# One trunk layer: convolution, pooling, two attention mixers and gated feed-forward

A Trainium2 kernel in Tile, and a series of changes to it. Each change is traced through the code, then its result is given.

The kernel keeps most activations feature-major in SBUF and streams the packed weights `wall` chunk by chunk; ScalarE and VectorE split each chunk into a rounded part `hi` and a remainder `lo`, four buffers each. TensorE accumulates each product in PSUM banks. In the feature-major blocks before the tail, the main product is in one half of a bank and the correction products in the other, and `halves` adds the two; `block_tm` and the tail add all three products in the same columns. The smaller mixer work is written as generators in `tasks` and `others`, and `side` advances them by a few yields after weight chunks of `block_fm` and `block_tm`, so the yield counts fix the order in which their instructions are emitted. Short-lived tiles rotate through tags such as "k4" (seven slots) and "ar" (two slots). Dependencies tracked on tiles order reads and writes across engines, and a new tile of a tag whose slots are all held waits until one of the holders has had its last access.

## The inputs

The reference program's inputs, by name, type and shape:

~~~text
x: float32 [1, 256, 2048]
norm_mix_g: float32 [1, 2048]
w_in: float32 [1, 2048, 5140]
conv_w: float32 [1, 3, 1, 512]
pool_w: float32 [1, 4, 128, 128]
pool_scale: float32 [1, 512]
gla_w_decay: float32 [1, 16, 256]
gla_b_decay: float32 [1, 256]
gla_out_g: float32 [1, 128]
fox_q_g: float32 [1, 128]
fox_k_g: float32 [1, 128]
fox_b_f: float32 [1, 4]
w_out: float32 [1, 2048, 2048]
norm_ffn_g: float32 [1, 2048]
w_gate: float32 [1, 2048, 5632]
w_up: float32 [1, 2048, 5632]
w_down: float32 [1, 5632, 2048]
~~~

## The kernel

This version passes the check below.

~~~python
from contextlib import ExitStack
import numpy as np
import concourse.bass as bass
import concourse.tile as tile
from concourse import mybir
from concourse._compat import with_exitstack
F32 = mybir.dt.float32
BF16 = mybir.dt.bfloat16
F32R = mybir.dt.float32r
U8 = mybir.dt.uint8
AF = mybir.ActivationFunctionType
ALU = mybir.AluOpType
AX = mybir.AxisListType
P = 128
T = 256
D = 2048
KT = D // P
FF = 5632
FT = FF // P
EPS = 1e-6
LOOK = 3
AHEAD = 200
WARM = 10
LEVELS = (32, 16, 8, 4, 2, 1)
CB, CC, CH, PU = 0, 512, 1024, 1536
GQ, GK, GV, GG, GA = 2048, 2304, 2560, 3072, 3584
FQ, FK, FV, FGATE = 3600, 4112, 4624, 5136
P_G1, P_G2, P_CONV, P_PSC, P_BDEC, P_OUTG, P_FQG, P_FKG, P_BF = 0, 16, 32, 44, 48, 50, 51, 52, 53
NPAR = 54
C_ID, C_ONE, C_CAUS, C_RST, C_CNT, NCON = 0, 128, 384, 640, 896, 960
def shape_constants():
    c = np.zeros((P, NCON), np.float32)
    i = np.arange(P)
    s, t = i[:, None], i[None, :]
    c[:, C_ID:C_ID + P] = s == t
    c[:, C_ONE:C_ONE + T] = 1.0
    c[:, C_CAUS + P:C_CAUS + T] = np.where(t <= s, 0.0, -1e30)
    c[:, C_RST:C_RST + T] = (np.arange(T) % 64) != 0
    for g in range(4):
        n = 2 << g
        c[:, C_CNT + 16 * g:C_CNT + 16 * (g + 1)] = np.float32(1.0) / np.minimum(np.arange(16) + 1, n).astype(np.float32)
    m = [(s // (2 * h) == t // (2 * h)) & (s // h != t // h) for h in LEVELS]
    m.append((s < 64) & (t >= 64))
    return c, np.stack(m, axis=1).astype(np.float32)
@with_exitstack
def trunk_kernel(ctx: ExitStack, tc: tile.TileContext, a, out):
    nc = tc.nc
    V, S, PE = nc.vector, nc.scalar, nc.tensor
    keep = ctx.enter_context(tc.tile_pool(name="keep", bufs=1))
    wpool = ctx.enter_context(tc.tile_pool(name="wpool", bufs=4))
    ev = ctx.enter_context(tc.tile_pool(name="ev", bufs=2))
    psA = ctx.enter_context(tc.tile_pool(name="psA", bufs=6, space=bass.MemoryType.PSUM))
    psM = ctx.enter_context(tc.tile_pool(name="psM", bufs=2, space=bass.MemoryType.PSUM))
    def acc():
        return psA.tile([P, 512], F32, name="acc")
    def misc():
        return psM.tile([P, 512], F32, name="misc")
    xT = keep.tile([P, KT, T], F32, name="xT")
    par = keep.tile([P, NPAR], F32, name="par")
    con = keep.tile([P, NCON], F32, name="con")
    u = keep.tile([P, KT, 2, T], F32R, name="u")
    rb = keep.tile([P, T], F32, name="rb")
    rcol = keep.tile([P, 2], F32, name="rcol")
    mixer = ExitStack()
    mx = mixer.enter_context(tc.tile_pool(name="mx", bufs=1))
    k4 = mixer.enter_context(tc.tile_pool(name="k4", bufs=7))
    k2 = mixer.enter_context(tc.tile_pool(name="k2", bufs=2))
    msk = mx.tile([P, 7, P], U8, name="msk")
    wdec = mx.tile([16, T], F32, name="wdec")
    poolw = mx.tile([P, 4, P], F32, name="poolw")
    y = mx.tile([P, KT, 2, T], F32R, name="y")
    wsm = y[:, 0:4].rearrange("p a b t -> p (a b t)").rearrange("p (k c) -> p k c", k=KT)
    wsm_raw = k2.tile([P, KT, 20], F32, name="wsm_raw", tag="ar", bufs=2)
    ident = con[:, C_ID:C_ID + P]
    ones = con[:, C_ONE:C_ONE + P]
    staged = {}
    issued = [0]
    total = a["wall"].shape[0]
    def stage_through(n, ahead=AHEAD, parts=1):
        while issued[0] <= min(n, total - 1):
            i = issued[0]
            raw = wpool.tile([P, 1024], F32, name="raw", bufs=4)
            hi = wpool.tile([P, 1024], F32R, name="hi")
            lo = wpool.tile([P, 1024], F32R, name="lo")
            with tc.high_priority(offset=ahead):
                for q in range(parts):
                    c = slice(q * 1024 // parts, (q + 1) * 1024 // parts)
                    nc.sync.dma_start(out=raw[:, c], in_=a["wall"][i][:, c])
                    S.copy(out=hi[:, c], in_=raw[:, c])
                    V.tensor_tensor(out=lo[:, c], in0=raw[:, c], in1=hi[:, c].bitcast(F32), op=ALU.subtract)
            staged[i] = (hi, lo)
            issued[0] += 1
    tasks, others = [], []
    used = [0]
    def side(n, queue=tasks):
        while n > 0 and queue:
            try:
                next(queue[0])
                n -= 1
            except StopIteration:
                queue.pop(0)
    def next_chunk():
        i = used[0]
        used[0] += 1
        stage_through(i + LOOK)
        return staged.pop(i)
    def block_fm(rhs, order, steps=0, tail=False):
        b = [acc(), acc()]
        n = len(order)
        for c0 in range(0, n, 4):
            hi, lo = next_chunk()
            hi = hi.rearrange("p (k c) -> p k c", k=4)
            lo = lo.rearrange("p (k c) -> p k c", k=4)
            for kk in range(4):
                k = order[c0 + kk]
                first, last = c0 + kk == 0, c0 + kk == n - 1
                if tail:
                    continue
                for m in range(2):
                    cs = slice(m * P, (m + 1) * P)
                    def whole():
                        PE.matmul(b[m], lhsT=hi[:, kk, cs], rhs=rhs[:, k], start=first, stop=last)
                    def rest():
                        PE.matmul(b[m][:, T:], lhsT=lo[:, kk, cs], rhs=rhs[:, k, 0], start=False, stop=False,
                                  skip_group_check=True)
                    for f in (whole, rest) if first else (rest, whole):
                        f()
            if tail:
                turns = [(kk, m) for kk in range(4) for m in range(2)]
                if c0 + 4 == n:
                    turns = [(kk, m) for m in range(2) for kk in range(4)]
                for kk, m in turns:
                    k = order[c0 + kk]
                    cs = slice(m * P, (m + 1) * P)
                    o = b[m][:, :T]
                    PE.matmul(o, lhsT=hi[:, kk, cs], rhs=rhs[:, k, 0], start=c0 + kk == 0, stop=False)
                    PE.matmul(o, lhsT=hi[:, kk, cs], rhs=rhs[:, k, 1], start=False, stop=False)
                    PE.matmul(o, lhsT=lo[:, kk, cs], rhs=rhs[:, k, 0], start=False, stop=c0 + kk == n - 1)
            side(steps)
            side(1, others)
        return b
    def block_lead():
        b = [acc(), acc()]
        for k0 in range(0, KT, 2):
            if k0 % 4 == 0:
                hi, lo = [v.rearrange("p (k c) -> p k c", k=4) for v in next_chunk()]
            def whole():
                for k in (k0, k0 + 1):
                    for m in range(2):
                        PE.matmul(b[m], lhsT=hi[:, k % 4, m * P:(m + 1) * P], rhs=u[:, k], start=k == 0,
                                  stop=k == KT - 1)
            def rest():
                for k in (k0, k0 + 1):
                    for m in range(2):
                        PE.matmul(b[m][:, T:], lhsT=lo[:, k % 4, m * P:(m + 1) * P], rhs=u[:, k, 0], start=False,
                                  stop=False, skip_group_check=True)
            end = k0 + 2 == KT
            for f in (rest, whole) if end else (whole, rest):
                f()
        return b
    def block_tm(steps=0):
        b = [acc(), acc()]
        for c0 in range(0, KT, 2):
            hi, lo = next_chunk()
            hi = hi.rearrange("p (k c) -> p k c", k=2)
            lo = lo.rearrange("p (k c) -> p k c", k=2)
            for kk in range(2):
                k = c0 + kk
                for t in range(2):
                    ts = slice(t * P, (t + 1) * P)
                    PE.matmul(b[t], lhsT=u[:, k, 0, ts], rhs=hi[:, kk], start=k == 0, stop=False)
                    PE.matmul(b[t], lhsT=u[:, k, 1, ts], rhs=hi[:, kk], start=False, stop=False)
                    PE.matmul(b[t], lhsT=u[:, k, 0, ts], rhs=lo[:, kk], start=False, stop=k == KT - 1)
            side(steps)
            side(1, others)
        return b
    def halves(bank):
        t1 = ev.tile([P, T], F32, name="t1")
        S.copy(out=t1, in_=bank[:, T:])
        t2 = ev.tile([P, T], F32, name="t2")
        V.tensor_tensor(out=t2, in0=bank[:, :T], in1=t1, op=ALU.add)
        return t2
    def split_into(dst, src):
        S.copy(out=dst[:, 0], in_=src)
        V.tensor_tensor(out=dst[:, 1], in0=src, in1=dst[:, 0].bitcast(F32), op=ALU.subtract)
    def split_scaled(dst, src, scale):
        S.activation(out=dst[:, 0], in_=src, func=AF.Copy, scale=scale)
        V.scalar_tensor_tensor(out=dst[:, 1], in0=src, scalar=scale, in1=dst[:, 0].bitcast(F32),
                               op0=ALU.mult, op1=ALU.subtract)
    def rsqrt_of(dst, src, pool, mul, n):
        v = pool.tile([P, n], F32, name=f"rs_v{n}")
        V.tensor_scalar(out=v, in0=src, scalar1=mul, scalar2=EPS, op0=ALU.mult, op1=ALU.add)
        r = pool.tile([P, n], F32, name=f"rs_r{n}")
        S.activation(out=r, in_=v, func=AF.Sqrt)
        V.reciprocal(out=r, in_=r)
        q = pool.tile([P, n], F32, name=f"rs_q{n}")
        V.tensor_tensor(out=q, in0=r, in1=r, op=ALU.mult)
        V.tensor_tensor(out=q, in0=q, in1=v, op=ALU.mult)
        V.tensor_scalar(out=q, in0=q, scalar1=-0.5, scalar2=1.5, op0=ALU.mult, op1=ALU.add)
        V.tensor_tensor(out=dst, in0=r, in1=q, op=ALU.mult)
    def token_rstd(sq):
        ps = misc()
        for t in range(2):
            PE.matmul(ps[:, t:t + 1], lhsT=sq[:, t * P:(t + 1) * P], rhs=con[:, C_ONE:C_ONE + 1], start=True, stop=True)
        rsqrt_of(rcol, ps[:, 0:2], ev, 1.0 / D, 2)
        yield
        yield
        ps2 = misc()
        for t in range(2):
            dg = ev.tile([P, P], F32, name="dg")
            V.tensor_scalar(out=dg, in0=ident, scalar1=rcol[:, t:t + 1], scalar2=None, op0=ALU.mult)
            PE.matmul(ps2[:, t * P:(t + 1) * P], lhsT=ones, rhs=dg, start=True, stop=True)
        S.copy(out=rb, in_=ps2[:, :T])
        yield
    first = tc.high_priority(offset=1000)
    first.__enter__()
    idle = k2.tile([P, 512], BF16, name="idle", tag="ee", bufs=1)
    V.memset(idle, 0.0)
    S.copy(out=rcol, in_=idle[:, 0:2])
    warm = misc()
    for i in range(WARM):
        PE.matmul(warm, lhsT=idle[:, 0:P], rhs=idle, start=True, stop=True)
    def split_u(k):
        g = par[:, P_G1 + k:P_G1 + k + 1]
        S.activation(out=u[:, k, 0], in_=xT[:, k], func=AF.Copy, scale=g)
        V.scalar_tensor_tensor(out=u[:, k, 1], in0=xT[:, k], scalar=g, in1=u[:, k, 0].bitcast(F32),
                               op0=ALU.mult, op1=ALU.subtract)
    nc.scalar.dma_start(out=par, in_=a["par"])
    V.memset(wsm.bitcast(F32), 0.0)
    for j in range(4):
        for h in (0, 2):
            ks = slice(4 * j + h, 4 * j + h + 2)
            nc.sync.dma_start(out=xT[:, ks], in_=a["xT"][:, ks])
            if h == 0:
                stage_through(j, 0, 2)
            split_u(4 * j + h)
            split_u(4 * j + h + 1)
    nc.sync.dma_start(out=wsm_raw, in_=a["wsm"])
    stage_through(4, 0)
    nc.sync.dma_start(out=con, in_=a["con"])
    stage_through(6, 0)
    nc.sync.dma_start(out=wdec, in_=a["wdec"])
    first.__exit__(None, None, None)
    sq = mx.tile([P, T], F32, name="sq")
    bs = acc()
    def first_norm():
        for j in range(4):
            part = k4.tile([P, 4, T], F32, name="sqp", tag="k4")
            S.activation(out=part, in_=xT[:, 4 * j:4 * j + 4], func=AF.Square)
            if j == 0:
                total_sq = part
            else:
                V.tensor_tensor(out=total_sq, in0=total_sq, in1=part, op=ALU.add)
            yield
        half = total_sq[:, 0:2]
        V.tensor_tensor(out=half, in0=half, in1=total_sq[:, 2:4], op=ALU.add)
        V.tensor_tensor(out=sq, in0=half[:, 0], in1=half[:, 1], op=ALU.add)
    def split_small():
        for c, w, s0 in ((0, 16, 0), (32, 4, 16)):
            S.copy(out=wsm[:, :, c:c + w], in_=wsm_raw[:, :, s0:s0 + w])
            V.tensor_tensor(out=wsm[:, :, 64 + c:64 + c + w], in0=wsm_raw[:, :, s0:s0 + w],
                            in1=wsm[:, :, c:c + w].bitcast(F32), op=ALU.subtract)
    def log_sigmoid(m, e, part, shape):
        S.activation(out=e, in_=e, func=AF.Exp, scale=-1.0)
        yield
        z = k2.tile(shape, F32, name="lsz", tag="qe", bufs=2)[part]
        V.tensor_scalar(out=z, in0=e, scalar1=2.0, scalar2=None, op0=ALU.add)
        w = k2.tile(shape, F32, name="lsw", tag="ke", bufs=2)[part]
        V.reciprocal(out=w, in_=z)
        yield
        yield
        yield
        yield
        V.tensor_tensor(out=z, in0=e, in1=w, op=ALU.mult)
        V.tensor_tensor(out=w, in0=z, in1=z, op=ALU.mult)
        yield
        V.tensor_scalar(out=e, in0=w, scalar1=1.0 / 13, scalar2=None, op0=ALU.mult)
        for c in (11, 9, 7, 5, 3):
            V.scalar_tensor_tensor(out=e, in0=e, scalar=1.0 / c, in1=w, op0=ALU.add, op1=ALU.mult)
            yield
        V.scalar_tensor_tensor(out=e, in0=e, scalar=1.0, in1=z, op0=ALU.add, op1=ALU.mult)
        V.scalar_tensor_tensor(out=m, in0=e, scalar=-2.0, in1=m, op0=ALU.mult, op1=ALU.add)
        yield
    gqT = k2.tile([P, 2, T], F32, name="gqT", bufs=1)
    gkT = k2.tile([P, 2, T], F32, name="gkT", bufs=1)
    cum = k2.tile([P, 2, T], F32, name="cum", bufs=1)
    pt = [k2.tile([P, 4, P], F32, name=f"pt{i}", bufs=1) for i in range(3)]
    fmin = mx.tile([36, T], F32, name="fmin")
    fe = fcum = mx.tile([36, T], F32, name="fe")
    fhl = [mx.tile([36, T], F32R, name=f"fhl{i}") for i in range(2)]
    sel = mx.tile([36, 512], F32R, name="sel")
    fcol = mx.tile([P, 2, 4], F32, name="fcol")
    fsel = slice(32, 36)
    def gates():
        t1 = k2.tile([36, 512], F32, name="sm1", tag="qe", bufs=2)
        S.copy(out=t1, in_=bs[64:100])
        t2 = k2.tile([36, 512], F32, name="sm2", tag="ke", bufs=2)
        V.tensor_tensor(out=t2, in0=bs[0:36], in1=t1, op=ALU.add)
        z = k2.tile([36, T], F32, name="smz", tag="qe", bufs=2)
        V.tensor_tensor(out=z, in0=t2[:, :T], in1=t2[:, T:], op=ALU.add)
        V.tensor_tensor(out=z, in0=z, in1=rb[0:36], op=ALU.mult)
        yield
        fs = slice(32, 36)
        bf = par[fs, P_BF:P_BF + 1]
        V.tensor_scalar(out=fmin[fs], in0=z[fs], scalar1=bf, scalar2=0.0, op0=ALU.add, op1=ALU.min)
        S.activation(out=fe[fs], in_=z[fs], func=AF.Abs, bias=bf)
        ps = misc()
        for f in range(2):
            PE.matmul(ps[:, f * T:(f + 1) * T], lhsT=wdec[:, f * P:(f + 1) * P], rhs=z[0:16], start=True, stop=True)
        m = k2.tile([P, 2, T], F32, name="gm", tag="ar", bufs=2)
        e = k2.tile([P, 2, T], F32, name="ge", tag="ee", bufs=1)
        for f in range(2):
            bd = par[:, P_BDEC + f:P_BDEC + f + 1]
            pf = ps[:, f * T:(f + 1) * T]
            V.tensor_scalar(out=m[:, f], in0=pf, scalar1=bd, scalar2=0.0, op0=ALU.add, op1=ALU.min)
            S.activation(out=e[:, f], in_=pf, func=AF.Abs, bias=bd)
        yield
        yield from log_sigmoid(m, e, slice(0, P), [P, 2, T])
        for f in range(2):
            V.tensor_tensor_scan(out=cum[:, f], data0=con[:, C_RST:C_RST + T], data1=m[:, f], initial=0.0,
                                 op0=ALU.mult, op1=ALU.add)
        yield
    def forget():
        fs = slice(32, 36)
        yield from log_sigmoid(fmin[fs], fe[fs], fs, [36, T])
        V.tensor_tensor_scan(out=fcum[fs], data0=con[fs, C_ONE:C_ONE + T], data1=fmin[fs], initial=0.0,
                             op0=ALU.mult, op1=ALU.add)
        V.tensor_scalar(out=sel[fs].rearrange("p (h q) -> p h q", h=4),
                        in0=ident[fs, 32:36, None].broadcast_to([4, 4, P]), scalar1=-1.0, scalar2=None, op0=ALU.mult)
        V.tensor_copy(out=fhl[0][fs], in_=fcum[fs])
        V.tensor_tensor(out=fhl[1][fs], in0=fcum[fs], in1=fhl[0][fs].bitcast(F32), op=ALU.subtract)
        yield
        yield
        ps = misc()
        for t in range(2):
            PE.transpose(out=ps[:, t * 4:t * 4 + 4], in_=fcum[fs, t * P:(t + 1) * P], identity=ident[fs, 32:36])
        V.tensor_copy(out=fcol.rearrange("p t h -> p (t h)"), in_=ps[:, 0:8])
        yield
    def scores(qe, ke, pairs):
        banks = [misc(), misc()]
        for n, (st, tt) in enumerate(pairs):
            for h in range(4):
                b = slice(64 * (h % 2), 64 * (h % 2) + 64)
                c = 2 * n + h // 2
                PE.matmul(banks[h % 2][:, c * P:(c + 1) * P], lhsT=ke[b, h // 2, st * P:(st + 1) * P],
                          rhs=qe[b, h // 2, tt * P:(tt + 1) * P], start=True, stop=True)
        return [x[:, :2 * len(pairs) * P].rearrange("p (c t) -> p c t", t=P) for x in banks]
    def gla():
        V.tensor_copy(out=msk, in_=msk_raw)
        a64 = None
        args = [(gqT, gkT)]
        for li in range(9):
            if li < 8:
                ar = k2.tile([P, 2, T], F32, name="ar", bufs=2)
                if li < 6:
                    h = LEVELS[li]
                    cv = cum.rearrange("p f (n two h) -> p (f n) two h", two=2, h=h)
                    av = ar.rearrange("p f (n two h) -> p (f n) two h", two=2, h=h)
                    ref = cv[:, :, 0, h - 1:h].broadcast_to([P, T // h, h])
                    V.tensor_tensor(out=av[:, :, 0], in0=ref, in1=cv[:, :, 0], op=ALU.subtract)
                    V.tensor_tensor(out=av[:, :, 1], in0=cv[:, :, 1], in1=ref, op=ALU.subtract)
                else:
                    cv = cum.rearrange("p f (c t) -> p f c t", c=4)
                    av = ar.rearrange("p f (c t) -> p f c t", c=4)
                    def last(c):
                        return cv[:, :, c, 63:64].broadcast_to([P, 2, 64])
                    if li == 6:
                        for c in (0, 2):
                            V.tensor_tensor(out=av[:, :, c], in0=last(c), in1=cv[:, :, c], op=ALU.subtract)
                            V.tensor_copy(out=av[:, :, c + 1], in_=cv[:, :, c + 1])
                        a64 = av
                    else:
                        V.tensor_tensor(out=av[:, :, 0], in0=a64[:, :, 0], in1=last(1), op=ALU.add)
                        V.tensor_tensor(out=av[:, :, 1], in0=last(1), in1=cv[:, :, 1], op=ALU.subtract)
                        V.tensor_copy(out=av[:, :, 2], in_=cv[:, :, 2])
                        V.tensor_tensor(out=av[:, :, 3], in0=cv[:, :, 3], in1=last(2), op=ALU.add)
                yield
                ee = k2.tile([P, 2, T], F32, name="ee", bufs=1)
                S.activation(out=ee, in_=ar, func=AF.Exp, scale=1.0 / 16)
                qe = k2.tile([P, 2, T], F32, name="qe", bufs=2)
                V.tensor_tensor(out=qe, in0=gqT, in1=ee, op=ALU.mult)
                yield
                ke = k2.tile([P, 2, T], F32, name="ke", bufs=2)
                V.tensor_tensor(out=ke, in0=gkT, in1=ee, op=ALU.mult)
                args.append((qe, ke))
                yield
            if li == 1:
                yield
                yield
            qa, ka = args.pop(0)
            if li < 8:
                for ps, dst in zip(scores(qa, ka, ((0, 0), (1, 1))), pt):
                    if li == 0:
                        V.tensor_tensor(out=dst, in0=ps, in1=ident[:, None, :].broadcast_to([P, 4, P]), op=ALU.mult)
                    else:
                        V.copy_predicated(out=dst, mask=msk[:, li - 1][:, None, :].broadcast_to([P, 4, P]), data=ps)
                    yield
            else:
                for ps, e in zip(scores(qa, ka, ((0, 1),)), range(2)):
                    S.copy(out=pt[2][:, 2 * e:2 * e + 2], in_=ps)
                yield
    def head_rstd(dst, src, n):
        s2 = k2.tile([P, n, P], F32, name="hsq", tag="ar", bufs=2)
        S.activation(out=s2, in_=src, func=AF.Square)
        V.tensor_reduce(out=dst, in_=s2, axis=AX.X, op=ALU.add)
    def gla_out(gv, sgg):
        ob = k4.tile([P, 2, 4, P], F32, name="ob", tag="k4")
        ss = mx.tile([P, 8], F32, name="gss")
        for t in range(2):
            ps = misc()
            for h in range(4):
                o = ps[:, h * P:(h + 1) * P]
                vs = slice(h * P, (h + 1) * P)
                if t == 0:
                    PE.matmul(o, lhsT=pt[h % 2][:, h // 2], rhs=gv[:, 0, vs], start=True, stop=True)
                else:
                    PE.matmul(o, lhsT=pt[2][:, 2 * (h % 2) + h // 2], rhs=gv[:, 0, vs], start=True, stop=False)
                    PE.matmul(o, lhsT=pt[h % 2][:, 2 + h // 2], rhs=gv[:, 1, vs], start=False, stop=True)
            S.copy(out=ob[:, t], in_=ps.rearrange("p (h v) -> p h v", h=4))
            head_rstd(ss[:, 4 * t:4 * t + 4], ob[:, t], 4)
            yield
        rs = mx.tile([P, 8], F32, name="grs")
        rsqrt_of(rs, ss, mx, 1.0 / P, 8)
        yield
        obv = ob.rearrange("p t h v -> p (t h) v")
        V.tensor_tensor(out=sgg, in0=sgg, in1=obv, op=ALU.mult)
        yield
        V.tensor_tensor(out=obv, in0=sgg, in1=rs[:, :, None].broadcast_to([P, 8, P]), op=ALU.mult)
        yield
        yield
        yield
        yield
        yield
        og = par[:, P_OUTG:P_OUTG + 1]
        for h in range(4):
            ps = misc()
            for t in range(2):
                PE.transpose(out=ps[:, t * P:(t + 1) * P], in_=ob[:, t, h], identity=ident)
            split_scaled(y[:, 8 + h], ps[:, :T], og)
            yield
    def fox_qk(qk, qkT):
        ss = mx.tile([P, 16], F32, name="fss")
        for i in range(4):
            head_rstd(ss[:, 4 * i:4 * i + 4], qk[i // 2][:, i % 2].rearrange("p (h d) -> p h d", h=4), 4)
            yield
        rs = mx.tile([P, 16], F32, name="frs")
        rsqrt_of(rs, ss, mx, 1.0 / P, 16)
        yield
        for i in range(2):
            qn = k4.tile([P, 8, P], F32, name="qn", tag="k4")
            V.tensor_tensor(out=qn, in0=qk[i].rearrange("p t (h d) -> p (t h) d", h=4),
                            in1=rs[:, 8 * i:8 * i + 8, None].broadcast_to([P, 8, P]), op=ALU.mult)
            yield
            yield
            yield
            qT = k4.tile([P, 4, T], F32, name="qT", tag="k4")
            g = par[:, P_FQG + i:P_FQG + i + 1]
            for h in range(4):
                ps = misc()
                for t in range(2):
                    PE.transpose(out=ps[:, t * P:(t + 1) * P], in_=qn[:, t * 4 + h], identity=ident)
                if i == 0:
                    V.tensor_scalar(out=qT[:, h], in0=ps[:, :T], scalar1=g, scalar2=float(P) ** -0.5,
                                    op0=ALU.mult, op1=ALU.mult)
                else:
                    S.activation(out=qT[:, h], in_=ps[:, :T], func=AF.Copy, scale=g)
                yield
            qkT.append(qT)
    def fox(qkT, fv):
        qT, kT = qkT
        mxv = mx.tile([P, 2, 4], F32, name="mxv")
        sm = mx.tile([P, 2, 4], F32, name="sm")
        fs = slice(32, 36)
        fb = k4.tile([P, 4, T], F32, name="fb", tag="k4")
        for e in range(2):
            ps = misc()
            for h in (2 * e, 2 * e + 1):
                for i in range(2):
                    PE.matmul(ps[:, (h % 2) * T:(h % 2 + 1) * T], lhsT=sel[fs, h * P:(h + 1) * P], rhs=fhl[i][fs],
                              start=i == 0, stop=i == 1)
            S.copy(out=fb[:, 2 * e:2 * e + 2], in_=ps.rearrange("p (h s) -> p h s", h=2))
            yield
        pr = []
        caus = con[:, None, C_CAUS + P:C_CAUS + T].broadcast_to([P, 4, P])
        for t in range(2):
            n = (t + 1) * P
            if t:
                lg = k4.tile([P, 4, n], F32, name="lg1", tag="k4")
            else:
                lg = k2.tile([P, 4, n], F32, name="lg0", tag="ke", bufs=2)
            V.tensor_tensor(out=lg[:, :, t * P:], in0=fb[:, :, t * P:n], in1=caus, op=ALU.add)
            if t:
                V.tensor_copy(out=lg[:, :, :P], in_=fb[:, :, :P])
            yield
            for h in range(4):
                ps = misc()
                PE.matmul(ps[:, :n], lhsT=qT[:, h, t * P:(t + 1) * P], rhs=kT[:, h, :n], start=True, stop=True)
                V.scalar_tensor_tensor(out=lg[:, h], in0=ps[:, :n], scalar=fcol[:, t, h:h + 1], in1=lg[:, h],
                                       op0=ALU.add, op1=ALU.add)
                yield
            V.tensor_reduce(out=mxv[:, t], in_=lg, axis=AX.X, op=ALU.max)
            yield
            yield
            V.tensor_tensor(out=lg, in0=lg, in1=mxv[:, t, :, None].broadcast_to([P, 4, n]), op=ALU.subtract)
            S.activation(out=lg, in_=lg, func=AF.Exp)
            yield
            yield
            V.tensor_reduce(out=sm[:, t], in_=lg, axis=AX.X, op=ALU.add)
            V.reciprocal(out=sm[:, t], in_=sm[:, t])
            yield
            yield
            V.tensor_tensor(out=lg, in0=lg, in1=sm[:, t, :, None].broadcast_to([P, 4, n]), op=ALU.mult)
            pr.append(lg)
            yield
            yield
        yield
        pT0 = k4.tile([P, 4, T], F32, name="pT0", tag="k4")
        pT1 = k2.tile([P, 4, P], F32, name="pT1", tag="qe", bufs=2)
        for h in range(5):
            if h < 4:
                ps = misc()
                PE.transpose(out=ps[:, 0:P], in_=pr[0][:, h], identity=ident)
                PE.transpose(out=ps[:, P:2 * P], in_=pr[1][:, h, 0:P], identity=ident)
                PE.transpose(out=ps[:, 2 * P:3 * P], in_=pr[1][:, h, P:], identity=ident)
                S.copy(out=pT0[:, h], in_=ps[:, :T])
                S.copy(out=pT1[:, h], in_=ps[:, T:T + P])
                yield
            if h:
                ps = misc()
                hs = slice((h - 1) * P, h * P)
                PE.matmul(ps[:, 0:T], lhsT=fv[:, 0, hs], rhs=pT0[:, h - 1], start=True, stop=False)
                PE.matmul(ps[:, P:T], lhsT=fv[:, 1, hs], rhs=pT1[:, h - 1], start=False, stop=True)
                split_into(y[:, 11 + h], ps[:, :T])
                yield
    def pool(pp):
        ps2 = [mx.tile([P, 16 + T], F32, name=f"psum{e}") for e in range(2)]
        for e in range(2):
            V.memset(ps2[e][:, 0:16], 0.0)
        for i in range(4):
            src = pp[:, i]
            for e in range(i + 1):
                s = ps2[e % 2]
                d = 1 << e
                V.tensor_tensor(out=s[:, 16:], in0=src[:, 16:], in1=src[:, 16 - d:16 + T - d], op=ALU.add)
                src = s
                if e % 2:
                    yield
            df = k2.tile([P, T], F32, name="df", tag="ar", bufs=2)
            V.scalar_tensor_tensor(out=df[:, 16:], in0=s[:, 32:], scalar=1.0 / (2 * d), in1=pp[:, i, 32:],
                                   op0=ALU.mult, op1=ALU.subtract)
            V.tensor_tensor(out=df[:, :16], in0=s[:, 16:32], in1=con[:, C_CNT + 16 * i:C_CNT + 16 * i + 16],
                            op=ALU.mult)
            V.tensor_tensor(out=df[:, :16], in0=df[:, :16], in1=pp[:, i, 16:32], op=ALU.subtract)
            yield
            yield
            ps = misc()
            PE.matmul(ps[:, :T], lhsT=poolw[:, i], rhs=df, start=True, stop=True)
            split_scaled(y[:, 4 + i], ps[:, :T], par[:, P_PSC + i:P_PSC + i + 1])
            yield
    every = list(range(KT))
    def fm(dst, steps, lead=False):
        b = block_lead() if lead else block_fm(u, every, steps)
        def finish():
            for m in range(2):
                V.tensor_tensor(out=dst[m], in0=halves(b[m]), in1=rb, op=ALU.mult)
        if lead:
            return finish
        finish()
    def tm(name, steps, func=AF.Copy):
        d = k4.tile([P, 2, 512], F32, name=name, tag="k4")
        b = block_tm(steps)
        for t in range(2):
            S.activation(out=d[:, t], in_=b[t], func=func, scale=rcol[:, t:t + 1])
        return d
    later = fm([gqT[:, m] for m in range(2)], 0, True)
    def finish_gq():
        yield from first_norm()
        split_small()
        yield from token_rstd(sq)
        later()
        V.tensor_scalar(out=gqT, in0=gqT, scalar1=0.125, scalar2=None, op0=ALU.mult)
        yield
    def small():
        for k in range(KT):
            PE.matmul(bs, lhsT=wsm[:, k], rhs=u[:, k], start=k == 0, stop=k == KT - 1)
        yield
    tasks.append(finish_gq())
    tasks.append(small())
    tasks.append(gates())
    fm([gkT[:, m] for m in range(2)], 2)
    msk_raw = k4.tile([P, 7, P], F32, name="msk_raw", tag="k4")
    nc.sync.dma_start(out=msk_raw, in_=a["msk"])
    tasks.append(gla())
    gv = tm("gv", 2)
    sgg = tm("sgg", 2, AF.Silu)
    tasks.append(gla_out(gv, sgg.rearrange("p t (h v) -> p (t h) v", h=4)))
    tasks.append(forget())
    fq = tm("fq", 2)
    fk = tm("fk", 3)
    qkT = []
    tasks.append(fox_qk((fq, fk), qkT))
    fv = tm("fv", 2)
    nc.sync.dma_start(out=poolw, in_=a["poolw"])
    tasks.append(fox(qkT, fv))
    pp = k4.tile([P, 4, 16 + T], F32, name="pp", tag="k4")
    V.memset(pp[:, :, 0:16], 0.0)
    for j in range(2):
        fm([pp[:, 2 * j + m, 16:] for m in range(2)], 2)
    others.append(pool(pp))
    cu = k4.tile([P, 4, 2 + T], F32, name="cu", tag="k4")
    V.memset(cu[:, :, 0:2], 0.0)
    for j in range(2):
        fm([cu[:, 2 * j + m, 2:] for m in range(2)], 2)
    for j in range(2):
        hb = k2.tile([P, 2, T], F32, name="hb", tag="ar", bufs=2)
        hb = [hb[:, m] for m in range(2)]
        fm(hb, 2)
        for m in range(2):
            V.tensor_tensor(out=cu[:, 2 * j + m, 2:], in0=cu[:, 2 * j + m, 2:], in1=hb[m], op=ALU.mult)
    cy = k4.tile([P, 4, T], F32, name="cy", tag="k4")
    def conv():
        for i in range(4):
            def wj(j):
                return par[:, P_CONV + 4 * j + i:P_CONV + 4 * j + i + 1]
            V.tensor_scalar(out=cy[:, i], in0=cu[:, i, 2:], scalar1=wj(2), scalar2=None, op0=ALU.mult)
            for j in range(2):
                V.scalar_tensor_tensor(out=cy[:, i], in0=cu[:, i, j:j + T], scalar=wj(j), in1=cy[:, i],
                                       op0=ALU.mult, op1=ALU.add)
                yield
    others.append(conv())
    for j in range(2):
        hb = k2.tile([P, 2, T], F32, name="hb", tag="ar", bufs=2)
        hb = [hb[:, m] for m in range(2)]
        fm(hb, 4)
        for m in range(2):
            i = 2 * j + m
            V.tensor_tensor(out=cy[:, i], in0=cy[:, i], in1=hb[m], op=ALU.mult)
            split_into(y[:, i], cy[:, i])
    side(10 ** 6)
    side(10 ** 6, others)
    order = list(range(8, 16)) + list(range(4, 8)) + list(range(4))
    for j in range(KT // 2):
        b = block_fm(y, order)
        for m in range(2):
            i = 2 * j + m
            t2 = halves(b[m])
            V.tensor_tensor(out=xT[:, i], in0=t2, in1=xT[:, i], op=ALU.add)
            split_scaled(u[:, i], xT[:, i], par[:, P_G2 + i:P_G2 + i + 1])
            s1 = k2.tile([P, T], F32, name="s1", tag="ar", bufs=2) if i else sq
            nc.gpsimd.tensor_tensor(out=s1, in0=xT[:, i], in1=xT[:, i], op=ALU.mult)
            if i:
                nc.gpsimd.tensor_tensor(out=sq, in0=sq, in1=s1, op=ALU.add)
    mixer.close()
    ffn = ctx.enter_context(tc.tile_pool(name="ffn", bufs=1))
    hT = ffn.tile([P, FT, 2, T], F32R, name="hT")
    def finish_h(j, b):
        gt = halves(b[0])
        V.tensor_tensor(out=gt, in0=gt, in1=rb, op=ALU.mult)
        S.activation(out=gt, in_=gt, func=AF.Silu)
        up = halves(b[1])
        V.tensor_tensor(out=up, in0=up, in1=rb, op=ALU.mult)
        V.tensor_tensor(out=up, in0=up, in1=gt, op=ALU.mult)
        split_into(hT[:, j], up)
        yield
    for j in range(FT):
        if j == 0:
            early = block_fm(u, every)
            tasks += [token_rstd(sq), finish_h(0, early)]
        else:
            tasks.append(finish_h(j, block_fm(u, every, 2)))
            if j > 1:
                side(10)
    side(10)
    for j in range(KT // 2):
        tail = j == KT // 2 - 1
        b = block_fm(hT, list(range(FT)), tail=tail)
        for m in range(2):
            i = 2 * j + m
            t2 = ev.tile([P, T], F32, name="t2") if tail else halves(b[m])
            V.tensor_tensor(out=t2, in0=b[m][:, :T] if tail else t2, in1=xT[:, i], op=ALU.add)
            nc.sync.dma_start(out=out[i * P:(i + 1) * P], in_=t2)
def pack_columns(w, groups, per):
    rows = w.shape[0]
    parts = []
    for cols in groups:
        v = np.concatenate([w[:, lo:hi] for lo, hi in cols], axis=1)
        v = v.reshape(rows // (per * P), per, P, v.shape[1]).transpose(0, 2, 1, 3)
        parts.append(v.reshape(v.shape[0], P, -1))
    return parts
def lay_out(inputs):
    f = {k: np.asarray(v) for k, v in inputs.items()}
    w_in, w_out, w_down = f["w_in"][0], f["w_out"][0], f["w_down"][0]
    w_gu = np.concatenate([f["w_gate"][0], f["w_up"][0]], axis=1)
    a = {}
    a["xT"] = f["x"][0].T.reshape(KT, P, T).transpose(1, 0, 2)
    par = np.zeros((P, NPAR), np.float32)
    par[:, P_G1:P_G1 + KT] = f["norm_mix_g"][0].reshape(KT, P).T
    par[:, P_G2:P_G2 + KT] = f["norm_ffn_g"][0].reshape(KT, P).T
    par[:, P_CONV:P_CONV + 12] = f["conv_w"][0].reshape(12, P).T
    par[:, P_PSC:P_PSC + 4] = f["pool_scale"][0].reshape(4, P).T
    par[:, P_BDEC:P_BDEC + 2] = f["gla_b_decay"][0].reshape(2, P).T
    par[:, P_OUTG] = f["gla_out_g"][0]
    par[:, P_FQG] = f["fox_q_g"][0]
    par[:, P_FKG] = f["fox_k_g"][0]
    par[32:36, P_BF] = f["fox_b_f"][0]
    a["par"] = par
    a["con"], a["msk"] = shape_constants()
    a["wdec"] = f["gla_w_decay"][0]
    a["poolw"] = f["pool_w"][0].transpose(1, 0, 2)
    small = np.concatenate([w_in[:, GA:GA + 16], w_in[:, FGATE:FGATE + 4]], axis=1)
    a["wsm"] = small.reshape(KT, P, 20).transpose(1, 0, 2)
    def wide(c0, n=1):
        return [[(c0 + 256 * i, c0 + 256 * (i + 1))] for i in range(n)]
    parts = pack_columns(w_in, wide(GQ) + wide(GK), 4)
    parts += pack_columns(w_in, [[(c, c + 512)] for c in (GV, GG, FQ, FK, FV)], 2)
    parts += pack_columns(w_in, wide(PU, 2) + wide(CC, 2) + wide(CH, 2) + wide(CB, 2), 4)
    rows = np.concatenate([w_out[1024:], w_out[512:1024], w_out[:512]], axis=0)
    parts += pack_columns(rows, wide(0, 8), 4)
    parts += pack_columns(w_gu, [[(j * P, (j + 1) * P), (FF + j * P, FF + (j + 1) * P)] for j in range(FT)], 4)
    parts += pack_columns(w_down, wide(0, 8), 4)
    a["wall"] = np.concatenate(parts, axis=0)
    return {k: np.ascontiguousarray(v) for k, v in a.items()}
def kernel(**inputs):
    import concourse.bacc as bacc
    from concourse.bass_utils import run_bass_kernel_spmd
    arrays = lay_out(inputs)
    nc = bacc.Bacc("TRN2", target_bir_lowering=False, num_devices=1)
    a = {k: nc.dram_tensor("in_" + k, v.shape, mybir.dt.from_np(v.dtype), kind="ExternalInput").ap()
         for k, v in arrays.items()}
    out = nc.dram_tensor("out_T", (D, T), F32, kind="ExternalOutput").ap()
    with tile.TileContext(nc) as tc:
        trunk_kernel(tc, a, out)
    r = run_bass_kernel_spmd(nc, [{"in_" + k: v for k, v in arrays.items()}], core_ids=[0])
    return np.ascontiguousarray(r.results[0]["out_T"].T)[None]
~~~

## The check

Each version is built for the chip and then run in the instruction-level simulator with its race detector on. The run must end, and the outputs must be finite and agree with the reference within bounds. A version can fail by a data race (a PSUM bank conflict among them), a semaphore race, a deadlock, NaN or inf, wrong values, a read of memory that it has not written, or a refusal by the build. The simulator fills memory that was never written with NaN and refuses most reads of bytes that still belong to an earlier tile. Tile gives a tile its slot at its first write; tiles of one tag take their slots in the order in which the code first writes them, while other ready work may be reordered; a deadlock over slots is found when the kernel is built.

## Change 1, to the kernel above

~~~diff
--- before.py
+++ after.py
@@ -98,6 +98,7 @@
                 next(queue[0])
                 n -= 1
             except StopIteration:
+                print('END', used[0], queue[0].__name__, len(queue)-1)
                 queue.pop(0)
     def next_chunk():
         i = used[0]
@@ -285,8 +286,9 @@
     gkT = k2.tile([P, 2, T], F32, name="gkT", bufs=1)
     cum = k2.tile([P, 2, T], F32, name="cum", bufs=1)
     pt = [k2.tile([P, 4, P], F32, name=f"pt{i}", bufs=1) for i in range(3)]
+    fcum = mx.tile([36, T], F32, name="fcum")
     fmin = mx.tile([36, T], F32, name="fmin")
-    fe = fcum = mx.tile([36, T], F32, name="fe")
+    fe = mx.tile([36, T], F32, name="fe")
     fhl = [mx.tile([36, T], F32R, name=f"fhl{i}") for i in range(2)]
     sel = mx.tile([36, 512], F32R, name="sel")
     fcol = mx.tile([P, 2, 4], F32, name="fcol")
@@ -533,30 +535,30 @@
                 split_into(y[:, 11 + h], ps[:, :T])
                 yield
     def pool(pp):
-        ps2 = [mx.tile([P, 16 + T], F32, name=f"psum{e}") for e in range(2)]
-        for e in range(2):
-            V.memset(ps2[e][:, 0:16], 0.0)
-        for i in range(4):
-            src = pp[:, i]
-            for e in range(i + 1):
-                s = ps2[e % 2]
-                d = 1 << e
-                V.tensor_tensor(out=s[:, 16:], in0=src[:, 16:], in1=src[:, 16 - d:16 + T - d], op=ALU.add)
+        src = pp
+        dfs = []
+        for i in range(5):
+            if i < 4:
+                s = k4.tile([P, 4, 16 + T], F32, name="ps", tag="k4")
+                d = 1 << i
+                V.memset(s[:, i:, 0:16], 0.0)
+                V.tensor_tensor(out=s[:, i:, 16:], in0=src[:, i:, 16:], in1=src[:, i:, 16 - d:16 + T - d],
+                                op=ALU.add)
+                yield
                 src = s
-                if e % 2:
-                    yield
-            df = k2.tile([P, T], F32, name="df", tag="ar", bufs=2)
-            V.scalar_tensor_tensor(out=df[:, 16:], in0=s[:, 32:], scalar=1.0 / (2 * d), in1=pp[:, i, 32:],
-                                   op0=ALU.mult, op1=ALU.subtract)
-            V.tensor_tensor(out=df[:, :16], in0=s[:, 16:32], in1=con[:, C_CNT + 16 * i:C_CNT + 16 * i + 16],
-                            op=ALU.mult)
-            V.tensor_tensor(out=df[:, :16], in0=df[:, :16], in1=pp[:, i, 16:32], op=ALU.subtract)
-            yield
-            yield
-            ps = misc()
-            PE.matmul(ps[:, :T], lhsT=poolw[:, i], rhs=df, start=True, stop=True)
-            split_scaled(y[:, 4 + i], ps[:, :T], par[:, P_PSC + i:P_PSC + i + 1])
-            yield
+                df = k2.tile([P, T], F32, name="df", tag="ar", bufs=2)
+                V.scalar_tensor_tensor(out=df[:, 16:], in0=s[:, i, 32:], scalar=1.0 / (2 * d), in1=pp[:, i, 32:],
+                                       op0=ALU.mult, op1=ALU.subtract)
+                V.tensor_tensor(out=df[:, :16], in0=s[:, i, 16:32], in1=con[:, C_CNT + 16 * i:C_CNT + 16 * i + 16],
+                                op=ALU.mult)
+                V.tensor_tensor(out=df[:, :16], in0=df[:, :16], in1=pp[:, i, 16:32], op=ALU.subtract)
+                dfs.append(df)
+                yield
+            if i:
+                ps = misc()
+                PE.matmul(ps[:, :T], lhsT=poolw[:, i - 1], rhs=dfs[i - 1], start=True, stop=True)
+                split_scaled(y[:, 3 + i], ps[:, :T], par[:, P_PSC + i - 1:P_PSC + i])
+                yield
     every = list(range(KT))
     def fm(dst, steps, lead=False):
         b = block_lead() if lead else block_fm(u, every, steps)
~~~

The change computes pool's window sums across all channel groups at once in new k4 tiles, defers each matmul by one step, gives fcum its own tile and adds a print. Two things are to be checked: whether every k4 tile gets a slot without waiting on work that waits for it, and whether each df keeps its "ar" slot until its matmul has read it.

The tag "k4" has seven slots. The tasks ahead of `fox` hold 8 + 1 + 15 + 43 + 13 + 15 + 19 = 114 yields, and 112 have run when `cu` is cleared. In the next chunk pool writes its first `s`. In the second chunk steps 115 and 116 write `fb`. In the third pool reaches `V.memset(s[:, i:, 0:16], 0.0)` for its second `s`. By then `fv`, `pp`, two `qT`, `cu`, the first `s` and `fb` fill all seven slots.

The first `s` goes free after the add that writes the second. `pp` is read by later `df` steps. `cu` is read by `conv`, queued behind pool, into `cy`. `fb` and both `qT` are read while `lg1` is filled, and `fv` beside `pT0`. `cy`, `lg1` and `pT0` are "k4" tiles first written after the second `s`, so every holder waits behind the tile that waits for a holder.

For "ar", each matmul but the last reads `dfs[i - 1]` after `df` i is written, so at most two are live in two slots. Pool's twelve yields end before `hb` is written. The circle over "k4" is the deadlock.

Verdict: it deadlocks.

Result: the version deadlocked.

~~~text
DeadlockException: Deadlock detected!
Tile ps_1854 (needed by I-1855, InstMemset from kernel.py::544) is waiting for a slot of tag 'k4' of pool 'k4' (bufs=7); all of that tag's slots are held by cu_1749, fb_1810, fv_1320, pp_1497, ps_1783, qT_1611, qT_1730.
Tile t2_2263 (needed by I-2264, InstTensorTensor from kernel.py::182) is waiting for a slot of tag 't2' (without tag= or offset=, a tile's tag is its name) of pool 'ev' (bufs=2); all of that tag's slots are held by t2_2147, t2_2152.
Tile t1_2409 (needed by I-2410, InstTensorCopy from kernel.py::180) is waiting for a slot of tag 't1' (without tag= or offset=, a tile's tag is its name) of pool 'ev' (bufs=2); all of that tag's slots are held by t1_2261, t1_2266.
[cut]
~~~

## Change 2, to the kernel above

~~~diff
--- before.py
+++ after.py
@@ -421,7 +421,8 @@
             yield
         rs = mx.tile([P, 8], F32, name="grs")
         rsqrt_of(rs, ss, mx, 1.0 / P, 8)
-        yield
+        for _ in range(8):
+            yield
         obv = ob.rearrange("p t h v -> p (t h) v")
         V.tensor_tensor(out=sgg, in0=sgg, in1=obv, op=ALU.mult)
         yield
@@ -445,7 +446,8 @@
             yield
         rs = mx.tile([P, 16], F32, name="frs")
         rsqrt_of(rs, ss, mx, 1.0 / P, 16)
-        yield
+        for _ in range(3):
+            yield
         for i in range(2):
             qn = k4.tile([P, 8, P], F32, name="qn", tag="k4")
             V.tensor_tensor(out=qn, in0=qk[i].rearrange("p t (h d) -> p (t h) d", h=4),
~~~

The change adds yields after rsqrt_of in gla_out and fox_qk, so their later steps and the tasks behind them are emitted later. Two things are to be checked: whether the shifted first-write order of the k4 tiles still lets each get one of seven slots, and whether the "ar" tiles hsq, df and hb still free their two slots in turn.

`gla_out` now has 20 yields and `fox_qk` 21, so they run at steps 68 to 87 and 103 to 123, and `fox` at 124 to 160. `gv` is last read at 69, `sgg` at 79, `ob` at 87, `fq` at 110 and `fk` at 117. When the first `qT` is written at 113, `fk`, `fv`, `pp`, `qn`, `cu` and it make six. The second `qn` and `qT` each replace a dead tile. At 139 `lg1` joins `fv`, `pp`, `cu`, two `qT` and `fb`: seven tiles for seven slots. `fb` dies in that step, both `qT` by 143, and pool last reads `pp` before `cy` is written after 148 and `pT0` at 153. No request finds every slot held.

For "ar", each `hsq` is written and reduced inside one step: 68, 69 and 103 to 106. Pool starts after step 114. Each `df` is read by its matmul before the next is written, and each `hb` is read by the multiplies straight after its block, so two slots suffice. `fox` ends within the 176 steps the blocks supply, and the yields alter no operand.

Verdict: it passes the check.

Result: the version passed the check.

## Change 3, to the kernel above

~~~diff
--- before.py
+++ after.py
@@ -140,24 +140,19 @@
             side(1, others)
         return b
     def block_lead():
-        b = [acc(), acc()]
-        for k0 in range(0, KT, 2):
-            if k0 % 4 == 0:
-                hi, lo = [v.rearrange("p (k c) -> p k c", k=4) for v in next_chunk()]
-            def whole():
-                for k in (k0, k0 + 1):
-                    for m in range(2):
-                        PE.matmul(b[m], lhsT=hi[:, k % 4, m * P:(m + 1) * P], rhs=u[:, k], start=k == 0,
-                                  stop=k == KT - 1)
-            def rest():
-                for k in (k0, k0 + 1):
-                    for m in range(2):
-                        PE.matmul(b[m][:, T:], lhsT=lo[:, k % 4, m * P:(m + 1) * P], rhs=u[:, k, 0], start=False,
-                                  stop=False, skip_group_check=True)
-            end = k0 + 2 == KT
-            for f in (rest, whole) if end else (whole, rest):
-                f()
-        return b
+        banks = [acc(), acc()]
+        for c in range(KT // 2):
+            hi, lo = [v.rearrange("p (k c) -> p k c", k=2) for v in next_chunk()]
+            for kk in range(2):
+                k = 2 * c + kk
+                for part, h in ((hi, 0), (hi, 1), (lo, 0)):
+                    for m in range(4):
+                        PE.matmul(banks[m // 2][:, (m % 2) * T:(m % 2 + 1) * T], lhsT=part[:, kk, m * P:(m + 1) * P],
+                                  rhs=u[:, k, h], start=k == 0 and m % 2 == 0 and part is hi and h == 0,
+                                  stop=k == KT - 1 and part is lo, skip_group_check=True)
+            if c > 2:
+                side(1)
+        return [b.rearrange("p (m t) -> p m t", m=2) for b in banks]
     def block_tm(steps=0):
         b = [acc(), acc()]
         for c0 in range(0, KT, 2):
@@ -188,16 +183,14 @@
         V.scalar_tensor_tensor(out=dst[:, 1], in0=src, scalar=scale, in1=dst[:, 0].bitcast(F32),
                                op0=ALU.mult, op1=ALU.subtract)
     def rsqrt_of(dst, src, pool, mul, n):
-        v = pool.tile([P, n], F32, name=f"rs_v{n}")
+        w = pool.tile([P, 64 if pool is ev else 3 * n], F32, name=f"rs{n}")
+        v, r, q = [w[:, i * n:(i + 1) * n] for i in range(3)]
         V.tensor_scalar(out=v, in0=src, scalar1=mul, scalar2=EPS, op0=ALU.mult, op1=ALU.add)
-        r = pool.tile([P, n], F32, name=f"rs_r{n}")
         S.activation(out=r, in_=v, func=AF.Sqrt)
         V.reciprocal(out=r, in_=r)
-        q = pool.tile([P, n], F32, name=f"rs_q{n}")
         V.tensor_tensor(out=q, in0=r, in1=r, op=ALU.mult)
-        V.tensor_tensor(out=q, in0=q, in1=v, op=ALU.mult)
-        V.tensor_scalar(out=q, in0=q, scalar1=-0.5, scalar2=1.5, op0=ALU.mult, op1=ALU.add)
-        V.tensor_tensor(out=dst, in0=r, in1=q, op=ALU.mult)
+        V.scalar_tensor_tensor(out=q, in0=q, scalar=-0.5, in1=v, op0=ALU.mult, op1=ALU.mult)
+        V.scalar_tensor_tensor(out=dst, in0=q, scalar=1.5, in1=r, op0=ALU.add, op1=ALU.mult)
     def token_rstd(sq):
         ps = misc()
         for t in range(2):
~~~

The change makes block_lead accumulate four 256-column groups in two banks from eight chunks, and shortens rsqrt_of using one shared tile. Two things are to be checked: whether the chunks lay_out packs into wall match block_lead's two-k, 512-column reading and its chunk count, and whether fm's finish and halves receive banks in the shape and meaning they expect.

`lay_out` packs `wide(GQ) + wide(GK)` with `per` 4. Each group is 256 columns wide and gives 2048 / 512 = 4 chunks of four k by 256 columns. `block_lead` now views a chunk as two k by 512 columns and takes `KT // 2` = 8 chunks. It pairs `u[:, 0]` with the columns of k = 0 and k = 1, and it uses up the GK chunks, so the `gkT` block starts on GV's. Demand rises from 376 chunks to 380 while `wall` still has 376. These are real faults, but they would show later, in the values and in the last output block.

The banks come back as `b.rearrange("p (m t) -> p m t", m=2)`, of shape [128, 2, 256], each half a separate column group. `fm` still hands them to `halves`, whose `S.copy(out=t1, in_=bank[:, T:])` slices dimension 1, of length 2, from 256. `tasks` is empty during `block_lead`; the eighth step, in the fourth chunk of the `gkT` block, runs `later()` and reaches that line. The slice is out of range while the kernel is being traced, so the build stops there.

Verdict: the build refuses it.

Result: the version was refused by the build.

~~~text
IndexError: slice (Some(256), None, None) for dimension 1 is out of range [0, 2] for [128, 2, 256]
  line 98, in side: next(queue[0])
  line 573, in finish_gq: later()
  line 558, in finish: V.tensor_tensor(out=dst[m], in0=halves(b[m]), in1=rb, op=ALU.mult)
  line 174, in halves: S.copy(out=t1, in_=bank[:, T:])
~~~

## Change 4, to the kernel above

~~~diff
--- before.py
+++ after.py
@@ -79,7 +79,7 @@
     def stage_through(n, ahead=AHEAD, parts=1):
         while issued[0] <= min(n, total - 1):
             i = issued[0]
-            raw = wpool.tile([P, 1024], F32, name="raw", bufs=4)
+            raw = wpool.tile([P, 1024], F32, name="raw", bufs=3)
             hi = wpool.tile([P, 1024], F32R, name="hi")
             lo = wpool.tile([P, 1024], F32R, name="lo")
             with tc.high_priority(offset=ahead):
@@ -90,15 +90,15 @@
                     V.tensor_tensor(out=lo[:, c], in0=raw[:, c], in1=hi[:, c].bitcast(F32), op=ALU.subtract)
             staged[i] = (hi, lo)
             issued[0] += 1
-    tasks, others = [], []
+    tasks = []
     used = [0]
-    def side(n, queue=tasks):
-        while n > 0 and queue:
+    def side(n):
+        while n > 0 and tasks:
             try:
-                next(queue[0])
+                next(tasks[0])
                 n -= 1
             except StopIteration:
-                queue.pop(0)
+                tasks.pop(0)
     def next_chunk():
         i = used[0]
         used[0] += 1
@@ -137,7 +137,6 @@
                     PE.matmul(o, lhsT=hi[:, kk, cs], rhs=rhs[:, k, 1], start=False, stop=False)
                     PE.matmul(o, lhsT=lo[:, kk, cs], rhs=rhs[:, k, 0], start=False, stop=c0 + kk == n - 1)
             side(steps)
-            side(1, others)
         return b
     def block_lead():
         b = [acc(), acc()]
@@ -172,7 +171,6 @@
                     PE.matmul(b[t], lhsT=u[:, k, 1, ts], rhs=hi[:, kk], start=False, stop=False)
                     PE.matmul(b[t], lhsT=u[:, k, 0, ts], rhs=lo[:, kk], start=False, stop=k == KT - 1)
             side(steps)
-            side(1, others)
         return b
     def halves(bank):
         t1 = ev.tile([P, T], F32, name="t1")
@@ -236,11 +234,12 @@
             split_u(4 * j + h)
             split_u(4 * j + h + 1)
     nc.sync.dma_start(out=wsm_raw, in_=a["wsm"])
-    stage_through(4, 0)
+    first.__exit__(None, None, None)
     nc.sync.dma_start(out=con, in_=a["con"])
-    stage_through(6, 0)
     nc.sync.dma_start(out=wdec, in_=a["wdec"])
-    first.__exit__(None, None, None)
+    msk_raw = k4.tile([P, 7, P], F32, name="msk_raw", tag="k4")
+    nc.sync.dma_start(out=msk_raw, in_=a["msk"])
+    nc.sync.dma_start(out=poolw, in_=a["poolw"])
     sq = mx.tile([P, T], F32, name="sq")
     bs = acc()
     def first_norm():
@@ -285,8 +284,9 @@
     gkT = k2.tile([P, 2, T], F32, name="gkT", bufs=1)
     cum = k2.tile([P, 2, T], F32, name="cum", bufs=1)
     pt = [k2.tile([P, 4, P], F32, name=f"pt{i}", bufs=1) for i in range(3)]
+    fcum = mx.tile([36, T], F32, name="fcum")
     fmin = mx.tile([36, T], F32, name="fmin")
-    fe = fcum = mx.tile([36, T], F32, name="fe")
+    fe = mx.tile([36, T], F32, name="fe")
     fhl = [mx.tile([36, T], F32R, name=f"fhl{i}") for i in range(2)]
     sel = mx.tile([36, 512], F32R, name="sel")
     fcol = mx.tile([P, 2, 4], F32, name="fcol")
@@ -430,7 +430,6 @@
         yield
         yield
         yield
-        yield
         og = par[:, P_OUTG:P_OUTG + 1]
         for h in range(4):
             ps = misc()
@@ -558,27 +557,25 @@
             split_scaled(y[:, 4 + i], ps[:, :T], par[:, P_PSC + i:P_PSC + i + 1])
             yield
     every = list(range(KT))
-    def fm(dst, steps, lead=False):
-        b = block_lead() if lead else block_fm(u, every, steps)
-        def finish():
-            for m in range(2):
-                V.tensor_tensor(out=dst[m], in0=halves(b[m]), in1=rb, op=ALU.mult)
-        if lead:
-            return finish
-        finish()
+    def twice(row):
+        return row[:, None, :].broadcast_to([P, 2, T])
+    def fm(dst, steps):
+        b = block_fm(u, every, steps)
+        for m in range(2):
+            V.tensor_tensor(out=dst[m], in0=halves(b[m]), in1=rb, op=ALU.mult)
     def tm(name, steps, func=AF.Copy):
         d = k4.tile([P, 2, 512], F32, name=name, tag="k4")
         b = block_tm(steps)
         for t in range(2):
             S.activation(out=d[:, t], in_=b[t], func=func, scale=rcol[:, t:t + 1])
         return d
-    later = fm([gqT[:, m] for m in range(2)], 0, True)
+    tasks.append(first_norm())
+    lead = block_lead()
     def finish_gq():
-        yield from first_norm()
         split_small()
         yield from token_rstd(sq)
-        later()
-        V.tensor_scalar(out=gqT, in0=gqT, scalar1=0.125, scalar2=None, op0=ALU.mult)
+        V.scalar_tensor_tensor(out=gqT, in0=lead[0], scalar=0.125, in1=twice(rb), op0=ALU.mult, op1=ALU.mult)
+        V.tensor_tensor(out=gkT, in0=lead[1], in1=twice(rb), op=ALU.mult)
         yield
     def small():
         for k in range(KT):
@@ -588,25 +585,22 @@
     tasks.append(small())
     tasks.append(gates())
     fm([gkT[:, m] for m in range(2)], 2)
-    msk_raw = k4.tile([P, 7, P], F32, name="msk_raw", tag="k4")
-    nc.sync.dma_start(out=msk_raw, in_=a["msk"])
     tasks.append(gla())
     gv = tm("gv", 2)
     sgg = tm("sgg", 2, AF.Silu)
     tasks.append(gla_out(gv, sgg.rearrange("p t (h v) -> p (t h) v", h=4)))
     tasks.append(forget())
     fq = tm("fq", 2)
-    fk = tm("fk", 3)
+    fk = tm("fk", 2)
     qkT = []
     tasks.append(fox_qk((fq, fk), qkT))
     fv = tm("fv", 2)
-    nc.sync.dma_start(out=poolw, in_=a["poolw"])
     tasks.append(fox(qkT, fv))
     pp = k4.tile([P, 4, 16 + T], F32, name="pp", tag="k4")
     V.memset(pp[:, :, 0:16], 0.0)
     for j in range(2):
         fm([pp[:, 2 * j + m, 16:] for m in range(2)], 2)
-    others.append(pool(pp))
+    tasks.append(pool(pp))
     cu = k4.tile([P, 4, 2 + T], F32, name="cu", tag="k4")
     V.memset(cu[:, :, 0:2], 0.0)
     for j in range(2):
@@ -627,7 +621,7 @@
                 V.scalar_tensor_tensor(out=cy[:, i], in0=cu[:, i, j:j + T], scalar=wj(j), in1=cy[:, i],
                                        op0=ALU.mult, op1=ALU.add)
                 yield
-    others.append(conv())
+    tasks.insert(0, conv())
     for j in range(2):
         hb = k2.tile([P, 2, T], F32, name="hb", tag="ar", bufs=2)
         hb = [hb[:, m] for m in range(2)]
@@ -637,7 +631,6 @@
             V.tensor_tensor(out=cy[:, i], in0=cy[:, i], in1=hb[m], op=ALU.mult)
             split_into(y[:, i], cy[:, i])
     side(10 ** 6)
-    side(10 ** 6, others)
     order = list(range(8, 16)) + list(range(4, 8)) + list(range(4))
     for j in range(KT // 2):
         b = block_fm(y, order)
~~~

The change merges others into tasks, loads msk_raw and poolw early, cuts raw to three buffers and has finish_gq scale gqT and gkT straight from lead. Two things are to be checked: whether block_lead's banks hold the gqT and gkT values in the layout finish_gq reads, and whether the k4 tiles' new first-write order lets every one get a slot.

Chunks 0 to 3 of `wall` hold GQ alone, and `block_lead` puts features 0 to 127 in bank 0 and 128 to 255 in bank 1. `whole()` streams `rhs=u[:, k]`, both parts of `u`, so the left 256 columns of a bank hold the main product and the right 256 the correction, to which `rest()` adds. A query needs the sum of the halves. `finish_gq` now lays the 512 columns of `lead[0]` over `gqT`, [P, 2, T]: `gqT[:, 0]` gets the main product, and `gqT[:, 1]` gets the correction in place of features 128 to 255. Those go from `lead[1]` into `gkT` at step 8, and `fm` then overwrites `gkT` with the keys. `scores` reads `qe` at `h // 2`, so heads 2 and 3 use corrections as queries, and wrong values pass into `y`.

In "k4", `msk_raw` and four `sqp` tiles make five. The peak is at `lg1`, step 129, beside `fv`, `pp`, `cu`, two `qT` and `fb`: seven. `cy` follows at 137, after `fb` and both `qT` are dead, so the slots hold and the values are wrong.

Verdict: it gives wrong values.

Result: the version gave wrong values.

~~~text
output 0 (1, 256, 2048): relative error 8.692e-01 (under 2e-2 is asked for); farthest at (0, 182, 969): 223.66348266601562 for -349.042724609375
~~~
